# A change to a kernel

A Trainium2 kernel in raw Bass for eight cores. Each change is traced through the code before it is run; then its result is given, and at the end why.

## The inputs

From the reference program:

~~~python
D_MODEL = 2048
BATCH = 2
SEQ = 8192
DEPTH = 1
CHUNK = 64
D_MIX = D_MODEL
CONV_WIDTH = D_MIX // 2
CONV_HEADS = 8
CONV_HEAD_DIM = CONV_WIDTH // CONV_HEADS
CONV_K = 3
POOL_WIDTH = D_MIX - CONV_WIDTH
POOL_WINDOWS = (2, 4, 8, 16)
N_POOL_GROUPS = len(POOL_WINDOWS)
POOL_GROUP_DIM = POOL_WIDTH // N_POOL_GROUPS
IN_PROJ_WIDTH = 3 * CONV_WIDTH + POOL_WIDTH
D_FF = ((8 * D_MODEL // 3 + 255) // 256) * 256
EPS = 1e-6
kernel_name = "hybrid_shortconv_multiscale_pool_block"
def setup_inputs(seed: int = 0) -> dict:
    key = jax.random.key(seed)
    ks = jax.random.split(key, 16)
    L = DEPTH
    def nrm(k, shape, fan_in):
        return jax.random.normal(k, shape, jnp.float32) * (fan_in ** -0.5)
    def gain(k, shape):
        return 1.0 + 0.05 * jax.random.normal(k, shape, jnp.float32)
    return {
        "x": jax.random.normal(ks[0], (BATCH, SEQ, D_MODEL), jnp.float32),
        "ln_mix_pre": gain(ks[1], (L, D_MODEL)),
        "w_in": nrm(ks[2], (L, D_MODEL, IN_PROJ_WIDTH), D_MODEL),
        "conv_w": nrm(ks[3], (L, CONV_K, CONV_WIDTH), CONV_K),
        "pool_w": nrm(ks[4], (L, N_POOL_GROUPS, POOL_GROUP_DIM, POOL_GROUP_DIM), POOL_GROUP_DIM),
        "pool_scale": gain(ks[5], (L, POOL_WIDTH)),
        "w_out": nrm(ks[6], (L, D_MIX, D_MODEL), D_MIX),
        "ln_mix_post": gain(ks[7], (L, D_MODEL)),
        "ln_ffn_pre": gain(ks[8], (L, D_MODEL)),
        "w_gate": nrm(ks[9], (L, D_MODEL, D_FF), D_MODEL),
        "w_up": nrm(ks[10], (L, D_MODEL, D_FF), D_MODEL),
        "w_down": nrm(ks[11], (L, D_FF, D_MODEL), D_FF),
        "ln_ffn_post": gain(ks[12], (L, D_MODEL)),
    }
~~~

## The kernel

This version passes the check below. Parts that the changes do not touch are left out, as marked.

~~~python
import numpy as np
import concourse.bass as bass
import concourse.mybir as mybir
from concourse.bass_utils import run_bass_kernel_spmd
from contextlib import ExitStack
F32 = mybir.dt.float32
BF16 = mybir.dt.bfloat16
AF = mybir.ActivationFunctionType
ALU = mybir.AluOpType
N_CORES = 8
D = 2048
KC = 16
TT = 512
# ... lines 14 to 17 left out
FC = 44
EPS = 1e-6
NCONST = 160
C_G0, C_G1, C_G2, C_G3, C_CONV, C_PSC, C_INV = 0, 16, 32, 48, 64, 88, 96
STD_P = 3
class Count:
    def __init__(self, sem):
        self.sem, self.n, self.value = sem, 0, {}
    def tick(self, *events):
        self.n += 1
        for ev in events:
            self.value[ev] = self.n
        return 1
# ... lines 31 to 35 left out
    def at(self, *event):
        return self.value[event] if PASS["real"] else 1
# ... lines 38 to 41 left out
    def then_inc(self, sem, n):
        return self
class Queue:
    def __init__(self, engine):
        self.engine, self.past = engine, {}
    def wait_ge(self, sem, value):
        if self.engine is None or self.past.get(sem.name, 0) >= value:
            return
        self.past[sem.name] = value
        self.engine.wait_ge(sem, value)
    def matmul(self, out, **kw):
        return self.engine.matmul(out, **kw) if self.engine is not None else Nothing()
# ... lines 54 to 65 left out
class Ring:
    def __init__(self, slots):
        self.slots, self.turn, self.of, self.before, self.holder = list(slots), 0, {}, {}, {}
# ... lines 69 to 84 left out
    def give(self, *key):
        self.kept.discard(self.of[key])
# ... lines 87 to 106 left out
    assert ns == KC
    return plan, list(range(ng, KC))
STD_PLAN, STD_REST = std_plan()
# ... lines 110 to 118 stand in the diff
N_CONV_GU = 24
STD_F = [list(range(STD_P)), list(range(STD_P - 1, -1, -1))]
HALVES = [[(f, e2) for f in STD_F[par] for e2 in range(2)] for par in range(2)]
# ... lines 122 to 137 left out
    slot, before, before_sums, before_isums, turn, holder = {}, {}, [], [], [0, 1, 2, 3, 4], {}
# ... lines 139 to 157 left out
def build_program():
# ... lines 159 to 161 left out
    consts_d = nc.dram_tensor("consts", [128, NCONST], F32, kind="ExternalInput").ap()
# ... lines 163 to 172 left out
    with ExitStack() as es:
        def sb(name, shape, dt):
            return es.enter_context(nc.sbuf_tensor(name, shape, dt))
        def count(name):
            return Count(es.enter_context(nc.semaphore(name)))
        XG = sb("XG", [128, 56, TT], BF16)
        F0 = sb("F0", [128, FC, TT], BF16)
        F1 = sb("F1", [128, FC, TT], BF16)
        units = [sb(f"unit{i}", [128, 4096], BF16) for i in range(5)]
        Tt = [sb(f"tt{i}", [128, TT], F32) for i in range(10)]
        consts = sb("constsb", [128, NCONST], F32)
        ones = sb("ones", [128, 128], BF16)
        carry_cu = sb("carry_cu", [128, 8, 2], F32)
        carry_v = sb("carry_v", [128, 8, 16], F32)
# ... lines 187 to 189 left out
        small = sb("small", [128, 64], F32)
        banks = [es.enter_context(nc.psum_tensor(f"bank{i}", [128, TT], F32)) for i in range(8)]
        mm, ac, dv = count("mm_done"), count("act_done"), count("vec_done")
# ... lines 193 to 196 left out
        y_out = [count(f"y_out{i}") for i in range(8)]
# ... lines 198 to 202 left out
        consts_in, poolw_in, halo_in = count("consts_in"), count("poolw_in"), count("halo_in")
        every = [mm, ac, dv, *unit_in, *x_in[0], *x_in[1], *x1_out[0], *x1_out[1], *x1_back, *y_out, *y_end, *chunk_in.values(), *next_in, *rs_io, *conv,
                 consts_in, poolw_in, halo_in]
        block = es.enter_context(nc.Block())
        bank_ring, sq_ring, sc_ring = Ring(range(8)), Ring(range(4)), Ring((4, 5))
        gt_ring = Ring((0, 1, 2, 3, 4, 5, 6, 9))
        rings = [bank_ring, sq_ring, sc_ring, gt_ring]
        def ps(*key):
            return banks[bank_ring.of[key]]
# ... lines 212 to 220 left out
        def f32v(ap):
            return ap.bitcast(F32).rearrange("p a b -> p (a b)")
# ... lines 223 to 228 left out
        def ffv(par, i):
            if par:
                lo = 2 * i if i < 4 else 2 * i + 4
# ... lines 232 to 235 left out
        def ffv2(par, n):
            if par == 0:
                t, lo = XG, 32 + 4 * n if n < 6 else 4 * n
            else:
                t, lo = F0, 4 * n if n < 2 else 4 * n + 4
            return t[:, lo:lo + 4, :].bitcast(F32).rearrange("p (k a) b -> p k (a b)", a=2)
        def xs(k, where=0):
            return f32v(F0[:, 12 + 2 * k:14 + 2 * k, :]) if where == 0 else f32v(XG[:, 16 + 2 * k:18 + 2 * k, :])
        def xs2(n, where=0):
            t = F0[:, 12 + 4 * n:16 + 4 * n, :] if where == 0 else XG[:, 16 + 4 * n:20 + 4 * n, :]
# ... lines 246 to 250 left out
        def nxb(i):
            return f32v((F0, F1)[i // 2][:, 40 + 2 * (i % 2):42 + 2 * (i % 2), :])
        def mov(i):
# ... lines 254 to 259 stand in the diff
        def ffa(par, f):
            return (F0, F1)[par][:, f, :]
        def unit(st):
# ... lines 263 to 269 left out
        def XB(lo):
            return XG[:, lo:lo + 8, :]
        IT1, IT2, IT3 = F0[:, 36:44, :], F1[:, 20:28, :], F0[:, 28:36, :]
        def IT4(lo, hi):
            if hi <= 4:
                return F1[:, 28 + lo:28 + hi, :]
            t = Tt[lo // 2 - 2][:].bitcast(BF16).rearrange("p (k n) -> p k n", n=TT)
            return t[:, lo % 2:lo % 2 + hi - lo, :]
# ... lines 278 to 280 left out
        def tensor_program(q):
            def bank(*key, keep=False):
                b = bank_ring.take(*key, keep=keep)
                old = bank_ring.before[key]
                if old is not None and ac.has("bank", *old):
                    q.wait_ge(ac.sem, ac.at("bank", *old))
                if old is not None and dv.has("bank", *old):
                    q.wait_ge(dv.sem, dv.at("bank", *old))
                return banks[b]
# ... lines 290 to 293 left out
            def first_norm(t):
                b = bank("x_stat", t, keep=True)
                for kc in range(KC):
                    src = ac if kc % 2 == 0 else dv
                    q.wait_ge(src.sem, src.at("x_sq", t, kc))
                    ones_mm(b[:], sqv("x_sq", t, kc), kc == 0, kc == KC - 1).then_inc(
                        mm.sem, mm.tick(("x_stat", t, kc), ("sq", "x_sq", t, kc)))
                bank_ring.give("x_stat", t)
            def in_stage(p):
# ... lines 303 to 309 left out
                def halos(s, keep=False):
# ... lines 311 to 317 left out
                    i.then_inc(mm.sem, mm.tick(("halo", s)))
                def M(s, part):
                    par, j = SEQ[s]
                    if p == 0 and s == 0:
# ... lines 322 to 324 left out
                        for two in (cols(s)[:2], cols(s)[2:]):
                            unit_ready(two[0][1])
                            for k in range(KC):
                                q.wait_ge(dv.sem, dv.at("xg", p, par, k))
                                for name, st, col in two:
                                    i = q.matmul(bs[name][:], lhsT=wv(st, k, col), rhs=xg(par, k), start=k == 0, stop=k == KC - 1)
                                    if k == KC - 1:
                                        i.then_inc(mm.sem, mm.tick(("in", p, s, name)))
                    else:
                        for name, st, col in cols(s)[2 * part:2 * part + 2]:
# ... lines 335 to 340 left out
                            if par == 1 and name == "B":
                                done += [("unit", "in", p, j, 0), ("unit", "in", p, j, 1)]
                            i.then_inc(mm.sem, mm.tick(*done))
# ... lines 344 to 353 stand in the diff
                    b = bank("in", p, s, name)
                    unit_ready(st)
                    for k in range(KC):
# ... lines 357 to 362 left out
                    i.then_inc(mm.sem, mm.tick(*done))
                def seven(s):
                    j = SEQ[s][1]
                    st, z = ("in", p, j, 0), j % 2
                    unit_ready(st)
                    if p == 0:
                        halos(s, keep=True)
                    a = bank("ia", p, j, keep=True)
                    product(a, quad(st, 0), xgk(0), True, ("iP1", p, j))
                    b = bank("ib", p, j)
# ... lines 373 to 375 left out
                    q.wait_ge(ac.sem, ac.at("is1", p, j))
# ... lines 377 to 380 left out
                    q.wait_ge(ac.sem, ac.at("is5", p, j))
                    q.wait_ge(dv.sem, dv.at("iS4", p, j))
                    product(b, quad(st, 0), xgk(24), False, ("iP3", p, j))
                    q.wait_ge(ac.sem, ac.at("ih2", p, j))
# ... lines 385 to 392 left out
                    if p == 0:
                        bank_ring.give("halo", s)
                for s in range(16):
                    if SEQ[s][1] >= J0:
                        if SEQ[s][0] == 0:
# ... lines 398 to 409 left out
                    M(s, 1)
            def head_stats(p, s):
                par, j = SEQ[s]
# ... lines 413 to 431 stand in the diff
                    ones_mm(b[:], sqv("yp_sq", p, s, e2), e2 == 0, e2 == 1).then_inc(
                        mm.sem, mm.tick(("pst", p, s, e2), ("sq", "yp_sq", p, s, e2)))
            def acc_stats(what, p, par):
                b = bank(what, p, par)
                q.wait_ge(dv.sem, dv.at("acc_out", what, p, par))
                ones_mm(b[:], sqv("acc_out", what, p, par), True, True).then_inc(
                    mm.sem, mm.tick((what, p, par), ("sq", "acc_out", what, p, par)))
            def chain_stat(p, par, i):
                b = bank("cst", p, par, keep=True) if i == 0 else ps("cst", p, par)
                q.wait_ge(ac.sem, ac.at("x1_sq", p, par, i))
                ones_mm(b[:], csq(i), i == 0, i == KC - 1).then_inc(mm.sem, mm.tick(("cst", p, par, i)))
                if i == KC - 1:
                    bank_ring.give("cst", p, par)
            def out_tile(p, par):
                def block(i, lo, hi):
                    st = ("out", p, par, i // 2)
                    b = bank("out", p, par, i) if lo == 0 else ps("out", p, par, i)
                    unit_ready(st)
                    w = unit(st)[:, :].rearrange("p (k n) -> p k n", n=256)
                    for k in range(lo, hi):
                        q.wait_ge(dv.sem, dv.at("mixed", p, par, k))
                        inst = q.matmul(b[:], lhsT=w[:, k, (i % 2) * 128:(i % 2 + 1) * 128], rhs=mixed(par, k),
                                        start=k == 0, stop=k == KC - 1)
# ... lines 455 to 470 stand in the diff
                    if par == 1 and 3 <= i < 11:
                        chain_stat(p, 0, 2 * (i - 3))
                        chain_stat(p, 0, 2 * (i - 3) + 1)
            def std_tile(p, par):
                m = 0
                for f in STD_F[par]:
                    for e2 in range(2):
                        for z in range(2):
                            st = std_unit(p, par, f, z)
                            b = bank("std", p, par, f, e2, z)
                            unit_ready(st)
                            for h in range(2):
                                for k in range(8 * h, 8 * h + 8):
                                    o = (2 * e2 + h) * 1024 + (k % 8) * 128
                                    q.wait_ge(dv.sem, dv.at("xf", p, par, k))
                                    i = q.matmul(b[:], lhsT=unit(st)[:, o:o + 128], rhs=xg(par, k), start=k == 0, stop=k == KC - 1)
                                if h == 1:
                                    i.then_inc(mm.sem, mm.tick(("std", p, par, f, e2, z), ("unit", *st)))
# ... lines 489 to 494 left out
            def product(b, lhs, rhs, first, *done):
# ... lines 496 to 498 left out
                i.then_inc(mm.sem, mm.tick(*done))
            def xgk(lo):
                return lambda k: XG[:, lo + k, :]
            def gu_fast(p):
                for n in range(NG + 1):
# ... lines 504 to 530 left out
                    if p == 0 and 2 <= n < 34:
# ... lines 532 to 534 left out
                        ones_mm(b[:], sqv("nx_sq", t, kc), kc == 0, kc == KC - 1).then_inc(
                            mm.sem, mm.tick(("nx_stat", t, kc), ("sq", "nx_sq", t, kc)))
                        if kc == KC - 1:
                            bank_ring.give("nx_stat", t)
            def dn_tile(p, par):
                for c in range(8):
                    bs = [bank("dn", p, par, 2 * c), bank("dn", p, par, 2 * c + 1)]
                    for ch in range(3):
# ... lines 543 to 546 left out
                        for e2 in range(2):
# ... lines 548 to 554 left out
                            i.then_inc(mm.sem, mm.tick(*done))
# ... lines 556 to 562 left out
            i.then_inc(mm.sem, mm.tick(("halo_stat",)))
# ... lines 564 to 574 left out
        def scalar_program(q):
            def act(func, out, in_, *done, scale=1.0, bias=0.0):
                if func == AF.Copy:
                    return q.activation(out=out, in_=in_, func=func).then_inc(ac.sem, ac.tick(*done))
                return q.activation(out=out, in_=in_, func=func, scale=scale, bias=bias).then_inc(ac.sem, ac.tick(*done))
            def rsqrt(bank_key, n, out, *done):
                cols = out.shape[1]
                act(AF.Ln, out, ps(*bank_key)[:, 0:cols], ("bank", *bank_key), scale=1.0 / n, bias=EPS)
                q.wait_ge(ac.sem, ac.n)
                act(AF.Exp, out, out, *done, scale=-0.5)
            def sq_take(*key, lo=0):
                sq_ring.take(*key, lo=lo)
                old = sq_ring.before[key]
                if old is not None:
                    src = mm if mm.has("sq", *old) else dv
                    q.wait_ge(src.sem, src.at("sq", *old))
                return sqv(*key)
# ... lines 592 to 603 left out
            def first_norm(t):
                for kc in range(KC):
                    if kc % 2 == 0:
                        out = sq_take("x_sq", t, kc)
                        q.wait_ge(x_in[0][kc // 2].sem, x_in[0][kc // 2].at("x", t, kc // 2))
                        act(AF.Square, out, xs(kc), ("x_sq", t, kc))
                    else:
                        sq_ring.take("x_sq", t, kc)
# ... lines 612 to 636 stand in the diff
                    cu = wide(0)
                    if j < J0:
                        q.wait_ge(mm.sem, mm.at("in", p, s, "C"))
# ... lines 640 to 653 stand in the diff
                            q.wait_ge(dv.sem, dv.at("pp", p, s - 1))
                        act(AF.Copy, small[:, 0:2], ps("halo", s)[:, 14:16], ("haloC", s))
                    else:
                        if s >= 1:
                            q.wait_ge(dv.sem, dv.at("pp", p, s - 1))
                        q.wait_ge(ac.sem, ac.at("carry_cu", t - 1, j))
                        act(AF.Copy, cu[:, 0:2], carry_cu[:, j, :], ("cu0", p, s))
                    if t < NTILE - 1:
                        q.wait_ge(dv.sem, dv.at("cu", p, s))
                        if t > 0:
                            q.wait_ge(ac.sem, ac.at("cu0", p, s))
                        act(AF.Copy, carry_cu[:, j, :], cu[:, TT:TT + 2], ("carry_cu", t, j))
# ... lines 666 to 679 stand in the diff
                        q.wait_ge(ac.sem, ac.at("carry_v", t - 1, j))
                        act(AF.Copy, vb[:, 0:16], carry_v[:, j, :], ("v0", p, s))
# ... lines 682 to 687 stand in the diff
                    if p == 0 and s == 1:
# ... lines 689 to 699 stand in the diff
                rsqrt((what, p, par), D, out[:], (what, p, par))
            def evac(what, p, par, i, out):
                key = (what, p, par, i)
                q.wait_ge(mm.sem, mm.at(*key))
                if i == 0:
                    act(AF.Square, Tt[2][:], ps(*key)[:], ("e_sq", *key))
                else:
                    sq = sq_take("e_sq", *key)
                    act(AF.Square, sq, ps(*key)[:], ("e_sq", *key))
                act(AF.Copy, out, ps(*key)[:], ("e", *key), ("bank", *key))
                if i == KC - 1:
                    sq_ring.take("acc_out", {"out": "rs1", "dn": "rs3"}[what], p, par)
            def evac_out(p, par, i):
                if par == 1:
                    q.wait_ge(dv.sem, dv.at("x1", p, 0, i))
                elif i < 2:
                    q.wait_ge(dv.sem, dv.at("y", p, 15))
                elif i < 4:
                    q.wait_ge(dv.sem, dv.at("mixed", p, 1, 7))
                else:
                    q.wait_ge(dv.sem, dv.at("mixed", p, 1, 15))
                    q.wait_ge(mm.sem, mm.at("yp", p, 15, 1))
# ... lines 722 to 725 left out
                evac("out", p, par, i, mov(i))
            def chain_sq(p, par, i):
# ... lines 728 to 730 left out
                act(AF.Square, csq(i), xs(i, par), ("x1_sq", p, par, i))
            def chain_rsqrt(p, par):
                q.wait_ge(mm.sem, mm.at("cst", p, par, KC - 1))
                rsqrt(("cst", p, par), D, Tt[1][:], ("rs2", p, par))
# ... lines 735 to 743 stand in the diff
                    if par == 1 and i == 10:
                        chain_rsqrt(p, 0)
                    if par == 1 and 1 <= i < 9:
# ... lines 747 to 751 left out
            def std_tile(p, par):
                def silu(n):
                    f, e2 = HALVES[par][n]
# ... lines 755 to 757 left out
                    elif par == 1:
                        q.wait_ge(dv.sem, dv.at("ff", p, 0, 4 + n))
                    q.wait_ge(mm.sem, mm.at("std", p, par, f, e2, 0))
                    act(AF.Silu, Tt[(4, 9)[n % 2]][:], ps("std", p, par, f, e2, 0)[:], ("silu", p, par, n),
# ... lines 762 to 850 left out
        def vector_program(q):
            def tt(out, in0, in1, op, *done):
                return q.tensor_tensor(out=out, in0=in0, in1=in1, op=op).then_inc(dv.sem, dv.tick(*done))
            def stt(out, in0, scalar, in1, op1, *done):
                return q.scalar_tensor_tensor(out=out, in0=in0, scalar=scalar, in1=in1, op0=ALU.mult, op1=op1).then_inc(
                    dv.sem, dv.tick(*done))
            def own():
                q.wait_ge(dv.sem, dv.n)
            def first_norm(t):
                for kc in range(1, KC, 2):
# ... lines 861 to 865 left out
                    tt(sqv("x_sq", t, kc), xs(kc), xs(kc), ALU.mult, ("x_sq", t, kc))
                q.wait_ge(ac.sem, ac.at("x_rs", t))
                for kc in range(KC):
                    stt(xg(t, kc), xs(kc), cst(C_G0 + kc), Tt[t][:], ALU.mult, ("xg", 0, t, kc))
            def heads(p, s):
                par, j = SEQ[s]
                q.wait_ge(ac.sem, ac.at("head", p, s))
                q.wait_ge(dv.sem, dv.at("y", p, s))
# ... lines 874 to 881 stand in the diff
                    if p == 1 and par == 1 and c < 8:
# ... lines 883 to 890 stand in the diff
                    if j < J0:
                        q.wait_ge(ac.sem, ac.at("C", p, s))
                        C, u = mov(0), ps("in", p, s, "u")
                    elif par == 0:
                        q.wait_ge(dv.sem, dv.at("ic11", p, j))
                        C, u = mov(0), ps("ia", p, j)
                    else:
                        q.wait_ge(dv.sem, dv.at("ic22", p, j))
                        C, u = Tt[6], Tt[9]
                    if j < J0 or par == 0:
                        q.wait_ge(mm.sem, mm.at("in", p, s, "u"))
                    if s >= 1 and 2 * p + SEQ[s - 1][0] < NTILE - 1:
                        q.wait_ge(ac.sem, ac.at("carry_cu", 2 * p + SEQ[s - 1][0], SEQ[s - 1][1]))
                    if s >= 1:
                        q.wait_ge(dv.sem, dv.at("pp", p, s - 1))
                    held = ("bank", "in", p, s, "u") if j < J0 else ("bank", "ia", p, j) if par == 0 else ("cu", p, s)
                    tt(cu[:, 2:2 + TT], C[:, :], u[:, :], ALU.mult, ("cu", p, s), held)
                    if t == 0:
                        q.wait_ge(ac.sem, ac.at("haloC", s))
                        tt(cu[:, 0:2], small[:, 0:2], ps("halo", s)[:, 30:32], ALU.mult, ("cu0", p, s), ("bank", "halo", s))
                    own()
                    q.tensor_scalar(out=pp, in0=cu[:, 2:2 + TT], scalar1=cst(C_CONV + 16 + j), scalar2=None, op0=ALU.mult).then_inc(
                        dv.sem, dv.tick(("pp0", p, s)))
                    if t > 0:
                        q.wait_ge(ac.sem, ac.at("cu0", p, s))
                    own()
# ... lines 917 to 925 stand in the diff
                    q.wait_ge(dv.sem, dv.at("pp", p, s))
# ... lines 927 to 959 stand in the diff
                    if j >= J0 + 2:
                        q.wait_ge(mm.sem, mm.at("iP6", p, j - 2))
                    tt(SQ(z, 0), quad(st, 2), quad(st, 3), ALU.add, ("iS1", p, j))
                    own()
                    tt(SQ(z, 1), SQ(z, 0), quad(st, 0), ALU.subtract, ("iS2", p, j))
                def fold(j):
                    st, z = ("in", p, j, 0), j % 2
                    q.wait_ge(mm.sem, mm.at("iP1", p, j))
                    q.wait_ge(dv.sem, dv.at("iS2", p, j))
# ... lines 969 to 974 stand in the diff
                                q.wait_ge(y_out[n].sem, y_out[n].at("y", 0, 1, n))
                        tt(IT3, XB(24), XB(16), ALU.subtract, ("iT3", p))
                    q.wait_ge(mm.sem, mm.at("iP2", p, j))
                    q.wait_ge(ac.sem, ac.at("is1", p, j))
                    tt(mov(0), ps("ic", p, j)[:], mov(0), ALU.add, ("ic11", p, j), ("bank", "ic", p, j))
                    q.wait_ge(mm.sem, mm.at("iP3", p, j))
                    q.wait_ge(ac.sem, ac.at("ih2", p, j))
                    tt(Tt[6][:], ps("ib", p, j)[:], Tt[6][:], ALU.add, ("ic12", p, j), ("bank", "ib", p, j))
                    q.wait_ge(mm.sem, mm.at("iP7", p, j))
                    q.wait_ge(ac.sem, ac.at("is5", p, j))
                    tt(Tt[9][:], ps("ia", p, j)[:], Tt[9][:], ALU.add, ("ic22", p, j))
                def operand_sums(s):
                    if s == J0:
# ... lines 988 to 990 left out
                        tt(IT1, XB(16), XB(0), ALU.subtract)
                        own()
                        tt(IT2, XB(24), IT1, ALU.subtract)
                    if s == J0 + 1:
                        own()
                        tt(IT4(0, 4), XG[:, 8:12, :], IT2[:, 0:4, :], ALU.subtract)
                        tt(IT4(4, 6), XG[:, 12:14, :], IT2[:, 4:6, :], ALU.subtract)
                        tt(IT4(6, 8), XG[:, 14:16, :], IT2[:, 6:8, :], ALU.subtract, ("iT", p))
                if BEFORE_ISUMS[p] is not None:
                    q.wait_ge(mm.sem, mm.at("unit", *BEFORE_ISUMS[p]))
                for s in range(16):
                    par, j = SEQ[s]
                    if p == 0 and s == 1:
                        first_norm(1)
# ... lines 1005 to 1018 stand in the diff
                        tail_scale(0, 1, 2 * TAIL_PAIRS[s] + 1)
            def acc_add(what, p, par, i):
# ... lines 1021 to 1026 left out
                if i < KC - 1:
                    tt(Tt[2][:], Tt[2][:], sqv("e_sq", *key), ALU.add, ("acc", *key), ("sq", "e_sq", *key))
                else:
# ... lines 1030 to 1033 left out
                    tt(sqv(*out), Tt[2][:], sqv("e_sq", *key), ALU.add, ("sq", "e_sq", *key), out)
            def chain_scale(p, par, i):
                stt(mov(i), mov(i), cst(C_G1 + i), Tt[0][:], ALU.mult, ("ms", p, par, i))
# ... lines 1037 to 1040 left out
            def chain_x1(p, par, i):
# ... lines 1042 to 1046 left out
                tt(xs(i, par), mov(i), xs(i, par), ALU.add, ("x1", p, par, i))
            def chain_xf(p, par, i):
# ... lines 1049 to 1052 left out
                if par == 1 and i >= 1:
                    q.wait_ge(dv.sem, dv.at("xf", p, 1, i // 2))
                stt(xg(par, i), xs(i, par), cst(C_G2 + i), Tt[1][:], ALU.mult, ("xf", p, par, i))
# ... lines 1056 to 1064 stand in the diff
                    if par == 1 and 1 <= i < 9:
                        chain_x1(p, 0, 2 * i - 2)
                        chain_x1(p, 0, 2 * i - 1)
# ... lines 1068 to 1073 left out
            def std_tile(p, par):
                def gated(n):
                    f, e2 = HALVES[par][n]
                    q.wait_ge(mm.sem, mm.at("std", p, par, f, e2, 1))
                    q.wait_ge(ac.sem, ac.at("silu", p, par, n))
                    tt(ffa(par, 2 * f + e2), ps("std", p, par, f, e2, 1)[:], Tt[(4, 9)[n % 2]][:], ALU.mult,
                       ("ff", p, par, 2 * f + e2), ("std_end", p, par), ("bank", "std", p, par, f, e2, 1))
                m = 0
                for n, (f, e2) in enumerate(HALVES[par]):
# ... lines 1083 to 1105 left out
            def gu_fast(p):
                silus = {}
                def sums_a(n):
                    st, z = ("gu", p, n), n % 2
                    q.wait_ge(unit_at(st).sem, unit_at(st).at(*st))
                    if n >= 2:
                        q.wait_ge(mm.sem, mm.at("P6", p, n - 2))
                    tt(SQ(z, 0), quad(st, 2), quad(st, 3), ALU.add, ("S1", p, n))
                    own()
                    tt(SQ(z, 1), SQ(z, 0), quad(st, 0), ALU.subtract, ("S2", p, n))
                    tt(quad(st, 2), quad(st, 0), quad(st, 2), ALU.subtract, ("S3", p, n))
# ... lines 1117 to 1197 left out
            q.memset(ones[:], 1.0).then_inc(dv.sem, dv.tick(("ones",)))
            q.wait_ge(consts_in.sem, consts_in.at("consts"))
# ... lines 1200 to 1219 left out
        def gpsimd_program(q):
            state = {"load": 0, "conv": 0}
            def load(st):
                size, s = 4096, SLOT[st]
                old = BEFORE[st]
                if old is not None and old[0] == "isums":
                    q.wait_ge(mm.sem, mm.at("iP6", old[1], 7))
# ... lines 1227 to 1271 left out
            def load_pw(p):
                if p == 1:
                    q.wait_ge(mm.sem, mm.at("dn", 0, 0, KC - 1))
                q.dma_start(out=poolw, in_=pool_w_v).then_inc(poolw_in.sem, poolw_in.landed(("poolw", p)))
# ... lines 1276 to 1281 left out
            def add_y(p, par, n):
                q.wait_ge(x1_out[par][n].sem, x1_out[par][n].at("x1", p, par, n))
                q.wait_ge(dv.sem, dv.at("fs", p, par, 2 * n + 1))
                q.dma_start(out=yT[2 * p + par][:, 2 * n:2 * n + 2, :], in_=ffv2(par, n), accum_op=ALU.add).then_inc(
                    y_out[n].sem, y_out[n].landed(("y", p, par, n)))
# ... lines 1287 to 1329 left out
        def sync_program(q):
# ... lines 1331 to 1344 left out
            def load_chunk(t, kc, i, *ev):
                q.dma_start(out=Tt[i][:], in_=xt[t][:, kc, :]).then_inc(chunk_in[i].sem, chunk_in[i].landed(ev))
            q.dma_start(out=consts[:], in_=consts_d).then_inc(consts_in.sem, consts_in.landed(("consts",)))
            q.dma_start(out=xhalo[:], in_=xhalo_d).then_inc(halo_in.sem, halo_in.landed(("halo",)))
            for n in range(8):
                load_x(0, n, 0, "x", 0, n)
            for n in range(8):
                q.wait_ge(dv.sem, dv.at("xg", 0, 0, 2 * n + 1))
# ... lines 1353 to 1367 stand in the diff
                q.wait_ge(mm.sem, mm.at("out", p, 0, KC - 1))
                for n in range(4, 8):
                    load_x(2 * p + 1, n, 1, "x", 2 * p + 1, n, "r")
# ... lines 1371 to 1374 left out
                if p == 0:
                    q.wait_ge(x1_out[0][7].sem, x1_out[0][7].at("x1", 0, 0, 7))
                    q.wait_ge(dv.sem, dv.at("xf", 0, 0, KC - 1))
                    for n in range(32):
                        if n >= 4:
                            q.wait_ge(ac.sem, ac.at("nx_sq", *divmod(n - 4, KC)))
                        if n == 21:
                            q.wait_ge(ac.sem, ac.at("nx_rs", 0))
                            q.dma_start(out=rsd[0], in_=Tt[7][:]).then_inc(rs_io[0].sem, rs_io[0].landed(("rs_out", 0)))
# ... lines 1384 to 1387 left out
                    q.dma_start(out=rsd[1], in_=Tt[7][:]).then_inc(rs_io[1].sem, rs_io[1].landed(("rs_out", 1)))
                    q.wait_ge(dv.sem, dv.at("ff", 0, 0, FC - 1))
                    for t in range(2):
                        q.wait_ge(rs_io[t].sem, rs_io[t].at("rs_out", t))
                        q.dma_start(out=Tt[t][:], in_=rsd[t]).then_inc(rs_io[t].sem, rs_io[t].landed(("rs_in", t)))
# ... lines 1393 to 1396 left out
                if p == 1:
                    q.wait_ge(mm.sem, mm.at("P4", 1, NG - 1))
                    for n in range(N_ACC, 8):
                        if n >= 6:
                            q.wait_ge(y_out[n].sem, y_out[n].at("y", 1, 0, n))
# ... lines 1402 to 1408 left out
            for n in range(8):
                q.wait_ge(y_out[n].sem, y_out[n].at("y", 1, int(n < N_ACC), n))
# ... lines 1411 to 1504 left out
~~~

## The check

Each version is built for the chip and then run in the instruction-level simulator with its race detector on. The run must end, and the outputs must be finite and agree with the reference within bounds. A version can fail by a data race, a semaphore race, a deadlock, NaN or inf, wrong values, a read of memory that it has not written, or a refusal by the build. The simulator fills memory that was never written with NaN and refuses most reads of bytes that still belong to an earlier tile.

## Change 1, to the kernel above

~~~diff
--- before.py
+++ after.py
@@ -110,9 +110,12 @@
 N_ACC = 3
 J0 = 2
 SEQ = [(par, j) for par in (0, 1) for j in range(J0)] + [(par, j) for j in range(J0, 8) for par in (0, 1)]
-TAIL_PAIRS = [6, 7, 0, 1, 2, 3, 4, 5]
+TAIL_PAIRS = [6, 7, 5, 0, 1, 2, 3, 4]
 STEP = {pj: s for s, pj in enumerate(SEQ)}
 POOLED = [s for s in range(16) if SEQ[s][1] % 2 == 1]
+YP_AT = {s: s + 2 if SEQ[s][1] >= J0 or SEQ[s][0] == 1 else s + 1 for s in POOLED}
+YP = {n: [s for s in POOLED if YP_AT[s] == n] for n in range(18)}
+PST = {n: [s for s in POOLED if YP_AT[s] + 1 == n] for n in range(18)}
 GROUPS = [(kind, f) for f in range(STD_P, 22) for kind in ("g", "u")]
 NG = len(GROUPS)
 CONV_OUT_AT = [3, 4, 5, 7, 8, 9, 11, 12]
@@ -254,6 +257,8 @@
             return f32v(F1[:, 2 * i:2 * i + 2, :])
         def wide(i):
             return f32v(F1[:, 32 + 3 * i:35 + 3 * i, :])[:, 0:528]
+        def vbuf(par, j):
+            return f32v(F0[:, 24:27, :])[:, 0:528] if par == 1 and j >= J0 else wide(1)
         def PL(i):
             return F1[:, 12 + i, :]
         poolw = F0[:, 8:12, :].rearrange("p a b -> p (a b)").rearrange("p (g k n) -> p g k n", g=4, k=2)
@@ -344,10 +349,12 @@
                     if p == 0 and par == 0 and part == 0:
                         halos(s)
                 def stats(s):
-                    if s >= 2:
-                        pool_stats(p, s - 2)
+                    for x in PST[s]:
+                        pool_stats(p, x)
                     if s >= 1:
                         head_stats(p, s - 1)
+                    for x in YP[s]:
+                        pool_mm(p, x)
                 def plain(s, col):
                     par, j = SEQ[s]
                     name, st, c = cols(s)[col]
@@ -413,19 +420,18 @@
                 b = bank("hst", p, s)
                 q.wait_ge(ac.sem, ac.at("y_sq", p, s))
                 ones_mm(b[:], sqv("y_sq", p, s), True, True).then_inc(mm.sem, mm.tick(("hst", p, s), ("sq", "y_sq", p, s)))
-                if j % 2 == 1:
-                    g = j // 2
-                    for e2 in range(2):
-                        b = bank("yp", p, s, e2)
-                        q.wait_ge(dv.sem, dv.at("pl", p, par, j))
-                        q.wait_ge(poolw_in.sem, poolw_in.at("poolw", p))
-                        for k in range(2):
-                            i = q.matmul(b[:], lhsT=poolw[:, g, k, e2 * 128:(e2 + 1) * 128], rhs=PL(4 * par + (2 * g + k) % 4),
-                                         start=k == 0, stop=k == 1)
-                        i.then_inc(mm.sem, mm.tick(("yp", p, s, e2)))
+            def pool_mm(p, s):
+                par, j = SEQ[s]
+                g = j // 2
+                for e2 in range(2):
+                    b = bank("yp", p, s, e2)
+                    q.wait_ge(dv.sem, dv.at("pl", p, par, j))
+                    q.wait_ge(poolw_in.sem, poolw_in.at("poolw", p))
+                    for k in range(2):
+                        i = q.matmul(b[:], lhsT=poolw[:, g, k, e2 * 128:(e2 + 1) * 128], rhs=PL(4 * par + (2 * g + k) % 4),
+                                     start=k == 0, stop=k == 1)
+                    i.then_inc(mm.sem, mm.tick(("yp", p, s, e2)))
             def pool_stats(p, s):
-                if SEQ[s][1] % 2 != 1:
-                    return
                 b = bank("pst", p, s)
                 for e2 in range(2):
                     q.wait_ge(ac.sem, ac.at("yp_sq", p, s, e2))
@@ -455,16 +461,20 @@
                     if hi == KC:
                         inst.then_inc(mm.sem, mm.tick(("out", p, par, i), ("unit", *st)))
                 if par == 0:
+                    block(0, 0, KC - 2)
+                    head_stats(p, 15)
+                    pool_mm(p, 14)
+                    block(1, 0, KC - 2)
+                    block(2, 0, KC - 2)
                     pool_stats(p, 14)
-                    block(0, 0, KC - 2)
-                    block(1, 0, KC - 2)
-                    head_stats(p, 15)
-                    block(0, KC - 2, KC)
-                    block(1, KC - 2, KC)
+                    block(3, 0, KC - 2)
+                    pool_mm(p, 15)
+                    for i in range(4):
+                        block(i, KC - 2, KC)
                 for i in range(KC):
-                    if par == 1 or i >= 2:
+                    if par == 1 or i >= 4:
                         block(i, 0, KC)
-                    if par == 0 and i == 2:
+                    if par == 0 and i == 4:
                         pool_stats(p, 15)
                     if par == 1 and i == 0:
                         acc_stats("rs1", p, 0)
@@ -612,25 +622,32 @@
                 q.wait_ge(mm.sem, mm.at("x_stat", t, KC - 1))
                 rsqrt(("x_stat", t), D, Tt[t][:], ("x_rs", t))
             def heads(p, s):
-                par, j = SEQ[s]
                 out = sc_take("head", p, s)
                 q.wait_ge(mm.sem, mm.at("hst", p, s))
                 rsqrt(("hst", p, s), 128, out[:], ("head", p, s))
-                if j % 2 == 1:
-                    for e2 in range(2):
-                        q.wait_ge(mm.sem, mm.at("yp", p, s, e2))
-                        if s > POOLED[0]:
-                            q.wait_ge(dv.sem, dv.at("pool", p, POOLED[POOLED.index(s) - 1], e2))
-                        act(AF.Copy, mov(4 + e2), ps("yp", p, s, e2)[:], ("yp", p, s, e2))
-                        out = sq_take("yp_sq", p, s, e2)
-                        act(AF.Square, out, ps("yp", p, s, e2)[:], ("yp_sq", p, s, e2), ("bank", "yp", p, s, e2))
+            def pool_evac(p, s):
+                for e2 in range(2):
+                    q.wait_ge(mm.sem, mm.at("yp", p, s, e2))
+                    if s > POOLED[0]:
+                        q.wait_ge(dv.sem, dv.at("pool", p, POOLED[POOLED.index(s) - 1], e2))
+                    act(AF.Copy, mov(4 + e2), ps("yp", p, s, e2)[:], ("yp", p, s, e2))
+                    out = sq_take("yp_sq", p, s, e2)
+                    act(AF.Square, out, ps("yp", p, s, e2)[:], ("yp_sq", p, s, e2), ("bank", "yp", p, s, e2))
             def pools(p, s):
-                if SEQ[s][1] % 2 != 1:
-                    return
                 out = sc_take("pool", p, s)
                 q.wait_ge(mm.sem, mm.at("pst", p, s, 1))
                 rsqrt(("pst", p, s), 256, out[:], ("pool_rs", p, s))
             def in_stage(p):
+                def folds(s):
+                    par, j = SEQ[s]
+                    if j >= J0 and par == 0:
+                        q.wait_ge(mm.sem, mm.at("iP1", p, j))
+                        q.wait_ge(dv.sem, dv.at("cu", p, s - 1))
+                        act(AF.Copy, mov(0), ps("ia", p, j)[:], ("is1", p, j))
+                        q.wait_ge(mm.sem, mm.at("iP5", p, j))
+                        act(AF.Copy, Tt[9][:], ps("ib", p, j)[:], ("is5", p, j))
+                        q.wait_ge(mm.sem, mm.at("iP6", p, j))
+                        act(AF.Copy, Tt[6][:], ps("ia", p, j)[:], ("ih2", p, j))
                 def E0(s):
                     par, j = SEQ[s]
                     t = 2 * p + par
@@ -640,14 +657,6 @@
                         if s >= 1:
                             q.wait_ge(dv.sem, dv.at("cu", p, s - 1))
                         act(AF.Copy, mov(0), ps("in", p, s, "C")[:], ("C", p, s), ("bank", "in", p, s, "C"))
-                    elif par == 0:
-                        q.wait_ge(mm.sem, mm.at("iP1", p, j))
-                        q.wait_ge(dv.sem, dv.at("cu", p, s - 1))
-                        act(AF.Copy, mov(0), ps("ia", p, j)[:], ("is1", p, j))
-                        q.wait_ge(mm.sem, mm.at("iP5", p, j))
-                        act(AF.Copy, Tt[9][:], ps("ib", p, j)[:], ("is5", p, j))
-                        q.wait_ge(mm.sem, mm.at("iP6", p, j))
-                        act(AF.Copy, Tt[6][:], ps("ia", p, j)[:], ("ih2", p, j))
                     if t == 0:
                         q.wait_ge(mm.sem, mm.at("halo", s))
                         if s >= 1:
@@ -666,14 +675,17 @@
                 def E1(s):
                     par, j = SEQ[s]
                     t = 2 * p + par
-                    vb = wide(1)
+                    vb = vbuf(par, j)
+                    if j > J0:
+                        q.wait_ge(dv.sem, dv.at("pl", p, par, j - 1))
+                    elif s >= 1:
+                        q.wait_ge(dv.sem, dv.at("pl", p, *SEQ[3 if s > 3 else s - 1]))
+                    if p == 1 and s == 2 * J0 + 1:
+                        q.wait_ge(y_out[5].sem, y_out[5].at("y", 0, 1, 5))
                     q.wait_ge(mm.sem, mm.at("in", p, s, "v"))
-                    if s >= 1:
-                        q.wait_ge(dv.sem, dv.at("pl", p, *SEQ[s - 1]))
                     act(AF.Copy, vb[:, 16:16 + TT], ps("in", p, s, "v")[:], ("v", p, s), ("bank", "in", p, s, "v"))
-                    out = sq_take("y_sq", p, s)
-                    q.wait_ge(dv.sem, dv.at("y", p, s))
-                    act(AF.Square, out, mov(2 + s % 2), ("y_sq", p, s))
+                    if j < J0:
+                        y_square(s)
                     if t == 0:
                         act(AF.Copy, vb[:, 0:16], ps("halo", s)[:, 32:48], ("v0", p, s), ("bank", "halo", s))
                     else:
@@ -682,6 +694,12 @@
                     if t < NTILE - 1:
                         q.wait_ge(ac.sem, ac.at("v0", p, s))
                         act(AF.Copy, carry_v[:, j, :], vb[:, TT:TT + 16], ("carry_v", t, j))
+                    if j >= J0:
+                        y_square(s)
+                def y_square(s):
+                    out = sq_take("y_sq", p, s)
+                    q.wait_ge(dv.sem, dv.at("y", p, s))
+                    act(AF.Square, out, mov(2 + s % 2), ("y_sq", p, s))
                 if p == 1:
                     q.wait_ge(dv.sem, dv.at("xg", 1, 1, KC - 1))
                 for s in range(16):
@@ -689,11 +707,17 @@
                         first_norm(1)
                     if p == 1 and s == 0:
                         acc_rsqrt("rs3", 0, 1, Tt[3])
-                    E0(s)
-                    if s >= 2:
-                        pools(p, s - 2)
+                    folds(s)
+                    if SEQ[s][1] < J0 or SEQ[s][0] == 1:
+                        E0(s)
+                    for x in PST[s]:
+                        pools(p, x)
                     if s >= 1:
                         heads(p, s - 1)
+                    for x in YP[s]:
+                        pool_evac(p, x)
+                    if SEQ[s][1] >= J0 and SEQ[s][0] == 0:
+                        E0(s)
                     E1(s)
             def acc_rsqrt(what, p, par, out):
                 q.wait_ge(mm.sem, mm.at(what, p, par))
@@ -735,9 +759,11 @@
             def out_tile(p, par):
                 for i in range(KC):
                     if par == 0 and i == 0:
+                        heads(p, 15)
+                        pool_evac(p, 14)
                         pools(p, 14)
-                        heads(p, 15)
-                    if par == 0 and i == 2:
+                        pool_evac(p, 15)
+                    if par == 0 and i == 5:
                         pools(p, 15)
                     if par == 1 and i == 0:
                         acc_rsqrt("rs1", p, 0, Tt[0])
@@ -874,8 +900,6 @@
                 tt(mixed(par, j), mov(2 + s % 2), sc("head", p, s)[:], ALU.mult, ("mixed", p, par, j), ("sc", "head", p, s))
             def pools(p, s):
                 par, j = SEQ[s]
-                if j % 2 != 1:
-                    return
                 q.wait_ge(ac.sem, ac.at("pool_rs", p, s))
                 for e2 in range(2):
                     c = j - 1 + e2
@@ -883,8 +907,38 @@
                         q.wait_ge(y_out[c // 4].sem, y_out[c // 4].at("y", 0, 1, c // 4))
                     stt(mixed(par, 8 + c), mov(4 + e2), cst(C_PSC + c), sc("pool", p, s)[:], ALU.mult,
                         ("mixed", p, par, 8 + c), ("pool", p, s, e2), ("sc", "pool", p, s))
+            def window_sums(p, s):
+                par, j = SEQ[s]
+                t, g = 2 * p + par, j // 2
+                vb, sA, sB = vbuf(par, j), wide(2), wide(3)
+                q.wait_ge(ac.sem, ac.at("v0", p, s))
+                own()
+                tt(sA[:, 1:528], vb[:, 1:528], vb[:, 0:527], ALU.add)
+                cur = sA
+                if g >= 1:
+                    own()
+                    tt(sB[:, 3:528], sA[:, 3:528], sA[:, 1:526], ALU.add)
+                    cur = sB
+                if g >= 2:
+                    own()
+                    tt(sA[:, 7:528], sB[:, 7:528], sB[:, 3:524], ALU.add)
+                    cur = sA
+                if g >= 3:
+                    own()
+                    tt(sB[:, 15:528], sA[:, 15:528], sA[:, 7:520], ALU.add)
+                    cur = sB
+                if j >= 4:
+                    q.wait_ge(mm.sem, mm.at("yp", p, STEP[(par, (j - 4) | 1)], 1))
+                own()
+                pl = PL(4 * par + j % 4)
+                stt(pl, cur[:, 16:16 + TT], 1.0 / (2 << g), vb[:, 16:16 + TT], ALU.subtract, ("pl", p, par, j))
+                if t == 0:
+                    own()
+                    tt(small[:, 16:32], cur[:, 16:32], consts[:, C_INV + g * 16:C_INV + (g + 1) * 16], ALU.mult)
+                    own()
+                    tt(pl[:, 0:16], small[:, 16:32], vb[:, 16:32], ALU.subtract, ("pl", p, par, j))
             def in_stage(p):
-                cu, vb, sA, sB, pp = wide(0), wide(1), wide(2), wide(3), mov(1)
+                cu, pp = wide(0), mov(1)
                 def E0(s):
                     par, j = SEQ[s]
                     t = 2 * p + par
@@ -917,9 +971,7 @@
                     stt(pp, cu[:, 1:1 + TT], cst(C_CONV + 8 + j), pp, ALU.add)
                     own()
                     stt(pp, cu[:, 0:TT], cst(C_CONV + j), pp, ALU.add, ("pp", p, s))
-                def E1(s):
-                    par, j = SEQ[s]
-                    t, g = 2 * p + par, j // 2
+                def gate(s):
                     q.wait_ge(mm.sem, mm.at("in", p, s, "B"))
                     if s >= 2:
                         q.wait_ge(ac.sem, ac.at("y_sq", p, s - 2))
@@ -927,33 +979,8 @@
                     if s >= 2:
                         q.wait_ge(dv.sem, dv.at("mixed", p, *SEQ[s - 2]))
                     tt(mov(2 + s % 2), pp, ps("in", p, s, "B")[:], ALU.mult, ("y", p, s), ("bank", "in", p, s, "B"))
-                    q.wait_ge(ac.sem, ac.at("v0", p, s))
-                    if s >= 1:
-                        q.wait_ge(dv.sem, dv.at("pl", p, *SEQ[s - 1]))
-                    tt(sA[:, 1:528], vb[:, 1:528], vb[:, 0:527], ALU.add)
-                    cur = sA
-                    if g >= 1:
-                        own()
-                        tt(sB[:, 3:528], sA[:, 3:528], sA[:, 1:526], ALU.add)
-                        cur = sB
-                    if g >= 2:
-                        own()
-                        tt(sA[:, 7:528], sB[:, 7:528], sB[:, 3:524], ALU.add)
-                        cur = sA
-                    if g >= 3:
-                        own()
-                        tt(sB[:, 15:528], sA[:, 15:528], sA[:, 7:520], ALU.add)
-                        cur = sB
-                    if j >= 4:
-                        q.wait_ge(mm.sem, mm.at("yp", p, STEP[(par, (j - 4) | 1)], 1))
-                    own()
-                    pl = PL(4 * par + j % 4)
-                    stt(pl, cur[:, 16:16 + TT], 1.0 / (2 << g), vb[:, 16:16 + TT], ALU.subtract, ("pl", p, par, j))
-                    if t == 0:
-                        own()
-                        tt(small[:, 16:32], cur[:, 16:32], consts[:, C_INV + g * 16:C_INV + (g + 1) * 16], ALU.mult)
-                        own()
-                        tt(pl[:, 0:16], small[:, 16:32], vb[:, 16:32], ALU.subtract, ("pl", p, par, j))
+                    if SEQ[s][1] < J0:
+                        window_sums(p, s)
                 def sums_a(j):
                     st, z = ("in", p, j, 0), j % 2
                     q.wait_ge(unit_at(st).sem, unit_at(st).at(*st))
@@ -969,6 +996,8 @@
                     tt(quad(st, 2), quad(st, 0), quad(st, 2), ALU.subtract, ("iS3", p, j))
                     own()
                     tt(quad(st, 0), quad(st, 1), SQ(z, 1), ALU.subtract, ("iS4", p, j))
+                    if j > J0:
+                        window_sums(p, STEP[(1, j - 1)])
                     if j == J0:
                         if p == 1:
                             for n in (6, 7):
@@ -1005,14 +1034,21 @@
                     operand_sums(s)
                     if j >= J0 and par == 0:
                         fold(j)
-                    if s >= 2 * J0 - 1 and par == 1 and j < 7:
-                        sums_a(j + 1)
-                    E0(s)
-                    if s >= 2:
-                        pools(p, s - 2)
+                        if j < 7:
+                            sums_a(j + 1)
+                    if s == 2 * J0 - 1:
+                        sums_a(J0)
+                    if j < J0 or par == 1:
+                        E0(s)
+                    if j >= J0 and par == 1:
+                        window_sums(p, s - 1)
+                    for x in PST[s]:
+                        pools(p, x)
                     if s >= 1:
                         heads(p, s - 1)
-                    E1(s)
+                    if j >= J0 and par == 0:
+                        E0(s)
+                    gate(s)
                     if p == 1 and s < 8:
                         tail_start(0, 1)
                         tail_scale(0, 1, 2 * TAIL_PAIRS[s])
@@ -1056,9 +1092,10 @@
             def out_tile(p, par):
                 for i in range(KC):
                     if par == 0 and i == 0:
+                        window_sums(p, 15)
+                        heads(p, 15)
                         pools(p, 14)
-                        heads(p, 15)
-                    if par == 0 and i == 2:
+                    if par == 0 and i == 5:
                         pools(p, 15)
                     if par == 1 and i == 0:
                         chain_start(p, 0)
@@ -1353,15 +1390,15 @@
                 load_x(1, n, 0, "x", 1, n)
             for p in range(2):
                 if p == 0:
-                    for n in range(4):
+                    for n in range(3):
                         q.wait_ge(dv.sem, dv.at("xg", 0, 1, 2 * n + 1))
                         load_x(0, n, 0, "x", 0, n, "r")
                 else:
-                    for n in range(4):
+                    for n in range(3):
                         q.wait_ge(y_out[n + 2].sem, y_out[n + 2].at("y", 0, 1, n + 2))
                         load_x(2, n, 0, "x", 2, n, "r")
                 q.wait_ge(mm.sem, mm.at("in_done", p, 1))
-                for n in range(4, 8):
+                for n in range(3, 8):
                     load_x(2 * p, n, 0, "x", 2 * p, n, "r")
                 for n in range(4):
                     load_x(2 * p + 1, n, 1, "x", 2 * p + 1, n, "r")
~~~

### Trace

1. The hunks, in order.
 - (a) `TAIL_PAIRS` is reordered; `YP_AT`, `YP` and `PST` are added.
 - (b) `vbuf` puts the pool input of par 1, j >= 2 in F0[24:27].
 - (c) Tensor `stats` runs the pool statistics and pool matmuls from the tables.
 - (d) `pool_mm` is split out of `head_stats`.
 - (e) The tensor `out_tile` opens four blocks, and `pool_stats(p, 15)` moves from i == 2 to i == 4.
 - (f) Scalar gets `pool_evac`, `folds`, `y_square`, new waits in E1 and a later E0 for par 0.
 - (g) Scalar `out_tile` moves `pools(p, 15)` to i == 5.
 - (h) Vector gets `window_sums` and `gate`; `sums_a` moves into the fold step, and `out_tile` gets `window_sums(p, 15)` and `pools(p, 15)` at i == 5.
 - (i) Sync loads only n = 0..2 early and n = 3..7 after `in_done`.

2. Tables. SEQ gives s0=(0,0), s1=(0,1), s2=(1,0), s3=(1,1), s4=(0,2), s5=(1,2), and so on to s14=(0,7), s15=(1,7). POOLED is 1, 3, 6, 7, 10, 11, 14, 15. YP_AT gives 1→2, 3→5, 6→8, 7→9, 10→12, 11→13, 14→16, 15→17. PST is one later: 3, 6, 9, 10, 13, 14, 17. Steps 14 and 15 therefore fall outside the 16-trip loop, and the out_tile lines issue them by hand. Every pooled step is served once.

3. Does a pool matmul read PL before it is written? `pool_mm` waits `pl` of its own step. Step 1: pl(0,1) comes from `gate(1)`. Step 6 at PE step 8: pl(0,3) comes from `window_sums(p, s - 1)` at vector step 7. Step 7 at PE step 9: pl(1,3) comes from `fold(4)` at step 8, after iS4. Step 11 at 13: from `fold(6)` at step 12. The even j is written earlier on the same queue. Closed.

4. Is PL overwritten too early? `if j >= 4` waits `yp` of the older pair. Window 8 (j = 4) waits yp 1, a PE step 2 event. Window 9, inside `fold(5)`, waits yp 3 at PE step 5. Window 13, inside `fold(7)`, waits yp 7 at PE step 9. All of these come earlier, so there is neither overwriting nor a cycle.

5. Does the reused pool input hold? E1 for j > 2 waits pl(par, j-1); j = 2 on either parity waits pl of SEQ[3]. Par 0 uses wide(1) = F1[35:38] and par 1 uses F0[24:27], so each buffer has its own chain. The scratch pair wide(2), wide(3) is used on the vector engine only, and `own()` precedes each dependent operation. The Trainium skill says that the VectorE drain does not make a read-after-write safe, so these waits matter, and they are present.

6. F0[24:27] on its front side. At p = 0 the bytes held xs(6) and part of xs(7). The vector reads of `first_norm(1)` precede pl(1,1), which E1(5) waits for; the scalar reads come before scalar's own wait on mm `x_stat`, whose matmuls waited for those squares. At p = 1, ffv2(1, 5) has lo = 4·5+4 = 24, so the pair 5 store reads F0[24:28]. The new TAIL_PAIRS puts pair 5 at s = 2, and E1(5) waits `y_out[5].at("y", 0, 1, 5)`. That side closes.

7. F0[24:27] on its back side. The load target is `F0[12 + 4 * n:16 + 4 * n]`; n = 3 gives F0[24:28]. The early loops stop at n = 2, that is, at F0[24]. The n = 3 load follows
`q.wait_ge(mm.sem, mm.at("in_done", p, 1))`,
`for n in range(3, 8):`.
The wait is on the tensor engine's counter. What else must be finished there? Scalar E1(15) writes `vb[:, 16:16 + TT]` after mm ("in", p, 15, "v"), then v0 and reads for the carry. Vector reads vb in `window_sums(p, 15)`, which now stands in `out_tile` at i == 0, after `gate(15)`, which waits mm ("in", p, 15, "B").

8. Can `in_done` imply those accesses? Its tick is in a left-out line. Its name, and the next lines, which load x into XG[16:32] on the same wait, place it at the last input matmul of par 1. The only tensor consumer of pl(1,7) is `pool_mm(p, 15)`, issued in `out_tile`; no input matmul needs it. The scalar copy of v(15) comes after its own matmul, so the tensor queue does not wait for that copy either, except through later waits in the output stage. Before the change this wait only had to cover, in F0, F0[28:44], the tensor operands IT3 and IT1. The DMA into F0[24:28] and the ACT write and DVE reads of F0[24:27] therefore have no order between them. The body of `load_x` is left out; the callers carry their waits outside it, as `y_out[n + 2]` does. This is a data race at p = 0, again at p = 1.

9. Remaining places: rings. `sc_take` order on scalar at the end is head 15, pool 14, pool 15; vector uses heads(15), pools(14), pools(15). These agree. `pool_evac(p, 15)` waits pool 14, which vector issues from its i == 0 block. Closed.

10. Remaining: the output stage. `evac_out` for i >= 4 waits `dv.at("mixed", p, 1, 15)`, the product of vector `pools(p, 15)`, which needs scalar's `pool_rs` 15. That is now issued at i == 5. If `evac_out(p, 0, 4)` is called in trip 4, scalar waits on a value that its own later instruction must enable, and the queue stops. The call is in left-out lines 747-751; a call lagging by one trip would avoid it. PE itself is consistent: `pool_stats(p, 15)` follows block 4. This is a second, later fault, likely but not settled by the printed lines.

11. Remaining: the fold order. `sums_a(j + 1)` waits iP6 of j-1, which PE has issued by then. Scalar `folds` waits cu(s-1) before rewriting mov(0), Tt[9] and Tt[6], so the moved E0 still finds its operands. `pool_evac(7)` at step 9 waits pool 6; vector pools(6) is at step 9, after scalar's own pools(6). No cycle.

12. Weighing. The reload of x pair 3 over the par 1 pool buffer, guarded only by a tensor event, is met at the end of the first input stage, before the output-stage wait of step 10 can stop anything. The deadlock of step 10 would come a few instructions later. The forecast is a data race on F0[24:27], with a hang as the runner-up; the unseen tick of `in_done` leaves some doubt.

Verdict before the run: it fails with a data race (chance of passing: 12 in 100).

### Result

The version failed with a data race.

~~~text
PsumBankConflict: PSUM bank conflict (core 0): Activation READ(bank3) and the earlier DVE READ(bank3) both use PSUM bank 3, partitions 0-31, and nothing orders them: the earlier instruction is DVE instruction #122 and engine Activation is only synchronized with DVE instructions through #121.
Prior Instruction I-16302 : DVE TensorTensor out=[dt.float32@F1_set+8192:[[11264, 128], [1, 2]]] in=[dt.float32@small_set:[[64, 128], [1, 2]], dt.float32@bank3_set+30:[[512, 128], [1, 2]]] op=AluOpType.mult  update:S[vec_done]++1
Current Instruction I-13777 : ACT Activation out=[dt.float32@F1_set+8960:[[11264, 128], [1, 16]]] in=[dt.float32@bank3_set+32:[[512, 128], [1, 16]], 0, 1, 0] func=ActivationFunctionType.Copy  update:S[act_done]++1
~~~

## Trying a fix

Current ACT copies halo columns 32:48 into wide(1) as v0; prior DVE #122 multiplies columns 30:32 of the same bank3 into cu0. ACT knows only #121, `cu`, through its carry_cu wait. Formerly y_sq's wait for `y` preceded v0; the change moves `y_square` behind v0 for j >= J0. Waiting for cu0 beside v0 restores exactly the missing order.

Other slips: step 8's reload needs pl(1,7) and, at p=0, carry_v. In out_tile, eight bank takes from block 0 through block 3 bring yp 15 likely back to block 0's unfinished bank; keeping it prevents that. Step 10's trip-5 `pools(p, 15)` likely follows evac_out 4, which needs it; trip 4 supplies it.

~~~diff
--- before.py
+++ after.py
@@ -452,5 +452,5 @@
                 def block(i, lo, hi):
                     st = ("out", p, par, i // 2)
-                    b = bank("out", p, par, i) if lo == 0 else ps("out", p, par, i)
+                    b = bank("out", p, par, i, keep=hi < KC) if lo == 0 else ps("out", p, par, i)
                     unit_ready(st)
                     w = unit(st)[:, :].rearrange("p (k n) -> p k n", n=256)
@@ -461,4 +461,5 @@
                     if hi == KC:
                         inst.then_inc(mm.sem, mm.tick(("out", p, par, i), ("unit", *st)))
+                        bank_ring.give("out", p, par, i)
                 if par == 0:
                     block(0, 0, KC - 2)
@@ -688,4 +689,5 @@
                         y_square(s)
                     if t == 0:
+                        q.wait_ge(dv.sem, dv.at("cu0", p, s))
                         act(AF.Copy, vb[:, 0:16], ps("halo", s)[:, 32:48], ("v0", p, s), ("bank", "halo", s))
                     else:
@@ -764,5 +766,5 @@
                         pools(p, 14)
                         pool_evac(p, 15)
-                    if par == 0 and i == 5:
+                    if par == 0 and i == 4:
                         pools(p, 15)
                     if par == 1 and i == 0:
@@ -1096,5 +1098,5 @@
                         heads(p, 15)
                         pools(p, 14)
-                    if par == 0 and i == 5:
+                    if par == 0 and i == 4:
                         pools(p, 15)
                     if par == 1 and i == 0:
@@ -1399,4 +1401,7 @@
                         load_x(2, n, 0, "x", 2, n, "r")
                 q.wait_ge(mm.sem, mm.at("in_done", p, 1))
+                q.wait_ge(dv.sem, dv.at("pl", p, 1, 7))
+                if p == 0:
+                    q.wait_ge(ac.sem, ac.at("carry_v", 1, 7))
                 for n in range(3, 8):
                     load_x(2 * p, n, 0, "x", 2 * p, n, "r")
~~~

The cu0 wait orders both halo reads, and cu0 needs only scalar work already issued in E0. The reload waits for every reader of F0[24:27]. Four kept banks leave four for yp 15, block 4 and its statistics, the last after evacuation 1. Trip 4 can receive those statistics. No new wait appears to form a cycle. The hidden ring body, the unprinted evacuation order and the reordered input stage keep a second fault possible. Chance of passing: 66 in 100.

The patched version passed the check.

The run confirms a passing set of six edits, though not on a chip. The cu0 wait cures the reported conflict; the other hunks were not tested alone. The `keep` and trip-4 edits guess at left-out ring and evacuation lines. "Four kept banks leave four for … block 4" is false: `give` releases them before block 4. The reload waits also hold n = 4..7, though F0[24:28] needs them for n = 3 only, giving up that overlap.

## Why change 1 failed

The Trainium skill's PSUM page gives the rule: a ScalarE read and a VectorE read of one bank and quadrant at the same time raise PSUM_COLLISION and mostly return wrong data, whichever columns they read. A run on the chip is harmed whenever the two overlap; whether these short reads would overlap is not run.

Before the change, E1 waited `dv.at("y", p, s)` ahead of the v0 copy, and the vector engine ticks `y` after `cu0`.

The trace in hindsight. The verdict named the right class of failure but the outcome was reached by a wrong cause: step 8 decided it on F0[24:28], while the message names bank 3.

No step tested what the moved `y_square` had ordered.

Step 12's forecast, "a data race on F0[24:27]", is false as to what the run met first: the conflict reported is on the halo bank.

Step 10 is not borne out: its "second, later fault, likely" rested on left-out calls, and no run shows that hang. The patched version moves `pools(p, 15)` to trip 4 on both engines, so its pass does not show that trip 5 would stop. Its "PE itself is consistent" is unsupported, and the ring check of step 9 passed over the eight-slot `bank_ring`: while block 0 is open, nine more banks are taken, and the patched version adds `keep=hi < KC` and `bank_ring.give` to hold the open banks. The body of `take` is left out, and whether the failing version would stop there is not run.

Step 8 rested on the left-out `in_done` tick. The patched version puts `dv.at("pl", p, 1, 7)` and, for p == 0, `ac.at("carry_v", 1, 7)` ahead of the reload. That fits its suspicion, but the race itself is not run.

To carry over. When a wait moves past an access on its engine, list every access the old wait ordered through earlier ticks, and check PSUM reads by two engines on one bank and quadrant too.
